# A change to a kernel

A Trainium2 kernel in raw Bass. Each change is traced through the code before it is run; then its result is given, and at the end why.

## The inputs

From the reference program:

~~~python
D_MODEL = 1024
BATCH = 1
SEQ = 256
DEPTH = 1
HEAD_DIM = 128
DSA_HEADS = 4
MOBA_HEADS = 4
IDX_HEADS = 8
IDX_DIM = 64
DSA_TOPK_MAX = 256
MOBA_BLOCK = 256
MOBA_TOPK = 3
D_FF = -(-8 * D_MODEL // 768) * 256
ROPE_THETA = 10000.0
EPS = 1e-6
NEG = -1e30
DSA_Q_BLOCK = 128
MOBA_Q_BLOCK = 32
DSA_W = DSA_HEADS * HEAD_DIM
MOBA_W = MOBA_HEADS * HEAD_DIM
IN_SIZES = (DSA_W, DSA_W, DSA_W, IDX_HEADS * IDX_DIM, IDX_DIM, IDX_HEADS,
            MOBA_W, MOBA_W, MOBA_W, D_MODEL, D_MODEL)
IN_W = sum(IN_SIZES)
N_MOD = 6
DEPTH_2 = 2
N_A_LAYERS = DEPTH_2 // 2
N_B_LAYERS = DEPTH_2 - N_A_LAYERS
D_FF_2 = 2816
CONV_WIDTH = 3
N_HEADS = 16
HEAD_DIM_2 = D_MODEL // N_HEADS
N_KV_GROUPS = 4
HEADS_PER_GROUP = N_HEADS // N_KV_GROUPS
CMP_BLOCK = 32
CMP_STRIDE = 16
CMP_HIDDEN = 4 * HEAD_DIM_2
SEL_BLOCK = 64
N_SELECT = 16
WINDOW = 512
N_BRANCH = 3
N_KV_SLOTS = 6
QUERY_CHUNK = 32
FORCE_SCORE = 1e9
MASK_SCORE = -1e30
_drawn_inputs = setup_inputs
def setup_inputs(seed=0):
    out = dict(first_inputs(seed))
    for name, value in second_inputs(seed + 1).items():
        if name != "x":
            out[name + "_2"] = value
    return out
def setup_inputs(seed=0):
    import zlib
    import numpy as np
    out = dict(_drawn_inputs(seed))
    spreads = {}
    factors = {'g_mix_norm': 3.996,
     'g_ffn_norm': 2.802,
     'g_q_dsa': 8.0,
     'g_k_dsa': 8.0,
     'g_q_moba': 8.0,
     'g_k_moba': 8.0,
     'ffn_norm_2': 4.331,
     'kv_norm_2': 8.0,
     'cmp_pos_2': 3.219,
     'cmp_b1_2': 61.434,
     'k_norm_2': 8.0,
     'q_norm_2': 8.0}
    for name, (base, spread) in spreads.items():
        noise = np.random.default_rng([zlib.crc32(name.encode()), seed]).standard_normal(out[name].shape)
        drawn = base * np.exp(spread * noise) if base else spread * noise
        out[name] = __import__('jax').numpy.asarray(drawn.astype(out[name].dtype))
    for name, factor in factors.items():
        out[name] = (out[name] * factor).astype(out[name].dtype)
    return out
~~~

## The kernel

This version passes the check below. Parts that the changes do not touch are left out, as marked.

~~~python
from contextlib import ExitStack
import numpy as np
import concourse.bass as bass
from concourse import mybir
ALU = mybir.AluOpType
ACT = mybir.ActivationFunctionType
F32 = mybir.dt.float32
F32R = mybir.dt.float32r
BF16 = mybir.dt.bfloat16
AX = mybir.AxisListType
P = 128
T = 256
TT = T // P
D = 1024
KT = D // P
FF = 2816
GC = 256
NJ = FF // GC
UNIT = 2048
RING = 3
EARLY = 6
EARLY_MODS = (2, 0, 3)
FIRST_PAIR = (2, 1, 2, 1, 2)
HD = 128
NH = 4
IH, ID = 8, 64
TOPK = 64
NQ, DH, NG = 16, 64, 4
CB, CS = 32, 16
NC = (T - CB) // CS + 1
# ... lines 31 to 33 left out
HI_SCALE = (IH ** -0.5) * (ID ** -0.5)
C_ID, C_SEL, C_COSH, C_SINH = 0, 128, 256, 512
C_COSI, C_SINI, C_MASK, C_CM, C_CV, C_END = 768, 896, 1024, 1280, 1312, 1344
# ... lines 37 to 44 left out
        for tt in range(TT):
# ... lines 46 to 51 left out
    for tt in range(TT):
# ... lines 53 to 59 left out
THIRD = -1
# ... lines 61 to 64 left out
def make_plan():
    plan, units = [], []
    def add(kind, **a):
        item = dict(a, kind=kind)
        plan.append(item)
        return item
    def lin(stage, chunk, parts, before_evac=()):
        for part in range(parts):
# ... lines 73 to 76 left out
    def tgroup(stage, n, **a):
        return [dict(a, kind="tp", stage=stage, g=g) for g in range(n)]
    def ffn(f, stage, norm, then=None):
# ... lines 80 to 92 left out
    def begin_glu(stage, norm, pair=0, inside=None, frees=None):
# ... lines 94 to 98 left out
    def lin_out(stage, then, inside=()):
        part(stage, 0, 0, 2, inside=inside)
# ... lines 101 to 104 left out
        by_token_tile(stage, 1, 1, 2, between=tgroup("norm", 2, norm=then))
    def nsa_attention():
# ... lines 107 to 111 left out
        def pn(step):
            unit = sum(len(nsa_units(i)) for i in range(step))
            return [dict(kind="tp", stage="pn", g=0, c=unit + n_, step=step, br=br, kt=kt, last=(br, kt) == nsa_units(step)[-1])
                    for n_, (br, kt) in enumerate(nsa_units(step))]
        def one(kind, **a):
# ... lines 117 to 123 stand in the diff
        plan.extend(pair(4) + one("csq") + pn(1))
        plan.extend(pair(5) + one("nsa", c=1) + one("cs", tt=0))
        plan.extend(pair(6) + one("cse", tt=0) + one("cs2", tt=0) + one("cs", tt=1) + pn(2))
# ... lines 127 to 135 left out
        early = one("then split", unit=len(units) + 1 - RING)
# ... lines 137 to 160 left out
    def by_token_tile(stage, chunk, number, parts, between=(), behind=(), last=False):
        u = len(units)
        units.append((stage, chunk, number))
        for tt in range(TT):
# ... lines 165 to 171 left out
    def part(stage, chunk, number, parts, after=(), inside=(), held=False):
        subs = len(inside) if inside else 1
        for q in range(subs):
            add("lin", stage=stage, chunk=chunk, part=number, parts=parts, unit=len(units), sub=q, subs=subs)
            if inside:
                plan.extend(inside[q])
        units.append((stage, chunk, number))
        for a in after:
            plan.extend(a)
        if not held:
            add("then split", unit=len(units) - 1)
    def kvt(c, n):
        return [dict(kind="tp", stage="kvt", g=g, c=c) for g in range(n)]
    def evac(stage, chunk=0):
        return [dict(kind="evac", stage=stage, chunk=chunk)]
    def mod(m, half):
        return [dict(kind="mod", m=m, half=half)]
    def mod_load(m):
        return mod(m, 0) + mod(m, 1)
    def mod_row(m, half):
        return [dict(kind="tp", stage="mrow", g=m, c=half)]
    def mod_rows(m):
        return mod_row(m, 0) + mod_row(m, 1)
    def mod_sum(m):
        return [dict(kind="tp", stage="mod", g=m)]
    def topk(tt, piece):
        return [dict(kind="topk", tt=tt, piece=piece)]
# ... lines 199 to 202 left out
    index = [[dict(kind="ix", tt=tt, pair=pr)] for tt in range(TT) for pr in range(4)]
# ... lines 204 to 206 left out
    xt, xh = ([dict(kind=kind, g=g) for g in range(4)] for kind in ("xt", "xh"))
    mod_a = [dict(kind="mod_a", norm=0, half=half) for half in range(2)]
    plan.extend(mod_load(2) + mod_load(0))
# ... lines 210 to 242 stand in the diff
    part("ba", 0, 0, 1, [evac("bb", 0), mod_row(10, 0), mod(10, 1)])
    part("bb", 1, 0, 1, [mod_sum(9), mod_row(10, 1), evac("ba", 0), evac("bb", 1), tgroup("merged", 4)[:2]])
    add("mod_a", norm=1, half=0)
    by_token_tile("ba", 1, 0, 1, behind=mod(11, 0))
# ... lines 247 to 304 left out
    for item in plan:
# ... lines 306 to 318 left out
    def number(key, n=1):
        count[key] = count.get(key, 0) + n
        return count[key] - n
    raw, issue = {}, []
    unit_raw, pair_after, pi_of = {}, {}, {}
    def transfer(*entry):
        r = number("early") if entry[0] == "mod" and entry[1] in EARLY_MODS else EARLY + number("ring")
        raw[r] = entry
        issue.append(r)
        return r
    last_p = None
    for item in full:
# ... lines 331 to 342 left out
        elif k in ("lin", "evac"):
# ... lines 344 to 382 left out
    find, made = {}, {}
    for item in full:
        k, st = item["kind"], item.get("stage")
# ... lines 386 to 409 left out
    freed = {r: ("raw_done", e[1] + 1) if e[0] == "unit" else ("t_done", find["tg", "mrow", (e[2], e[1])] + 1) for r, e in raw.items()}
# ... lines 411 to 413 left out
PAIRED = ("norm", "normf", "o", "merged")
def two_block_program(nc, A, out):
    plan, units, raws, issue, unit_raw, find, pair_after, freed = make_plan()
    def rows(w):
        return w.rearrange("(k p) n -> p k n", p=P)
    w_mod, w_in = rows(A["w_mod"][0]), rows(A["w_in"][0])
# ... lines 420 to 425 left out
        stage, c, part = units[u]
        ks = slice(4 * part, 4 * part + 4)
        if stage in in_at:
# ... lines 429 to 432 left out
        if stage in plain:
# ... lines 434 to 449 left out
    with ExitStack() as ctx:
# ... lines 451 to 453 left out
        def sem(name):
            if name not in sems:
                sems[name] = ctx.enter_context(nc.semaphore(name))
            return sems[name]
        raw = sb("raw_ring", [RING, UNIT])
        w_hi = sb("w_hi_ring", [RING, UNIT], F32R)
        w_lo = sb("w_lo_ring", [RING, UNIT], F32R)
        h_hi = sb("h_hi", [KT, T], F32R)
        h_lo = sb("h_lo", [KT, T], F32R)
# ... lines 463 to 469 left out
        const = sb("const", [C_END])
# ... lines 471 to 479 left out
        rstd = sb("rstd", [TT])
# ... lines 481 to 492 left out
        arena = sb("arena", [arena_size])
        used = [0]
        def carve(*shape):
            n = int(np.prod(shape))
            v = arena[:, used[0]:used[0] + n]
            used[0] += n
            assert used[0] <= arena_size, (used[0], arena_size)
            if len(shape) == 1:
                return v
            names = "abcd"[:len(shape)]
            return v.rearrange(f"p ({' '.join(names)}) -> p {' '.join(names)}",
                               **{k: s for k, s in zip(names[1:], shape[1:])})
        s_s = carve(2, T)
        p_s = carve(2, T)
        pt_s = carve(2, T)
# ... lines 508 to 521 left out
        b_row = arena[:, 0:D]
        acc = carve(2, 512)
        pq = carve(TT, 512)
# ... lines 525 to 530 stand in the diff
        wi = carve(TT, IH)
        rl = carve(2, T)
        early = [v.rearrange("p (k n) -> p k n", k=4) for v in
# ... lines 534 to 552 left out
        hc = carve(256)
# ... lines 554 to 562 left out
        kc = carve(2, DH)
        kc_bd = carve(NG, 2, 16)
        v_bd = carve(NG, 256)
        gn = carve(TT, 48)
        q_n = carve(8, T)
        pqn = kv_d_flat[:, 0:1024].rearrange("p (t n) -> p t n", t=TT)
        pc_s = carve(16, 16)
        pc = carve(NQ, 32)
        pc_t = arena[:, 0:TT * 512].rearrange("p (t g q) -> p t g q", t=TT, g=NG)
# ... lines 572 to 577 stand in the diff
        def mask_of(item):
            if item["b"] == "dsa":
                return mask_d[:, item["tt"], 0:P * (item["tt"] + 1)]
            return const[:, C_MASK + P * (1 - item["tt"]):C_MASK + 2 * P]
        def wait_group(eng, tg):
            eng.wait_ge(sem(f"t_free{tg % 2}"), tg // 2 + 1)
        def wait_operand(eng, made):
            if made[0] == "xh":
                eng.wait_ge(sem("xh_done"), made[1] + 1)
            else:
                wait_group(eng, made[1])
# ... lines 589 to 591 left out
        def wait_pair(eng, pi):
            eng.wait_ge(sem(f"pair_free{pair_no(pi)}"), pair_after[pi])
        def wait_product(eng, stage, chunk):
            eng.wait_ge(sem("unit_used"), find["unit", stage, chunk] + 1)
# ... lines 596 to 616 left out
            def step(self, ins):
                self(ins)
                self.wait()
# ... lines 620 to 623 left out
        def _(sp):
# ... lines 625 to 632 left out
            sp.dma_start(const[:, 0:C_COSH], A["const"][:, 0:C_COSH]).then_inc(sem("const_full"), 16)
            sp.dma_start(rows2[0:8, :], A["c"].rearrange("a (r q) -> (a r) q", q=P)).then_inc(sem("c_full"), 16)
            sp.dma_start(rows2[8:56, :], A["b_mod"].rearrange("a (r q) -> (a r) q", q=P)).then_inc(sem("c_full"), 16)
# ... lines 636 to 642 left out
            while at < len(issue):
                r = issue[at]
                if r in loops:
# ... lines 646 to 648 left out
                    with sp.Fori(0, turns) as i:
                        for h in range(2):
                            for q in range(3):
                                rr = r + 3 * h + q
                                sp.wait_ge(sem("raw_done"), raws[rr - RING][1] + 1 + i * 6)
                                slot = rr % RING
                                if q < 2:
                                    src = gu[:, 4 * q:4 * q + 4, :, bass.ds((i * 2 + (first + 1 + h)) * GC, GC)]
                                else:
                                    src = down[f][:, bass.ds((i * 2 + (first + h)) * 2, 2), :]
                                fill(slot, UNIT, src)
                    at += 6 * turns
                    continue
                at += 1
                if r < EARLY:
                    _, m, hf_ = raws[r]
                    sp.dma_start(early[r], w_mod[:, 4 * hf_:4 * hf_ + 4, 512 * m:512 * m + 512]).then_inc(sem(f"early_full{r}"), 16)
                    continue
                if r >= RING + EARLY:
                    name, value = freed[r - RING]
                    sp.wait_ge(sem(name), value)
                if raws[r][0] == "mod":
                    _, m, hf_ = raws[r]
                    src, words = w_mod[:, 4 * hf_:4 * hf_ + 4, 512 * m:512 * m + 512], UNIT
# ... lines 673 to 727 left out
        def _(act):
# ... lines 729 to 742 left out
                    act.wait_ge(sem("unit_used"), gate)
# ... lines 744 to 746 left out
            for item in plan:
# ... lines 748 to 761 left out
                        act.wait_ge(sem("rstd_ready"), n)
# ... lines 763 to 770 left out
                if k == "xh":
# ... lines 772 to 774 left out
                    if g >= 2:
                        act.wait_ge(sem("xh_done"), g - 1)
                    for kk in range(2):
                        c = 2 * g + kk
                        ins = act.activation(hf[:, kk, T * (g % 2):T * (g % 2) + T], bank[2 + g][:, kk * T:(kk + 1) * T], ACT.Identity,
                                             scale=mod_s[:, 0, c:c + 1], bias=modc[:, 0, c:c + 1])
                    ins.then_inc(sem("hi_t"), 1)
# ... lines 782 to 793 stand in the diff
                    free = sem(f"t_free{tg % 2}")
                    if st == "norm":
                        col = {2: 16, 3: 48, 4: 24, 5: 64, 6: 32, 7: 56, 8: 40}[item["norm"]]
                        for kk in range(2):
                            ins = act.activation(h_hi[:, 2 * g + kk, :], b[:, kk * T:(kk + 1) * T], ACT.Copy,
                                                 scale=cols1[:, col + 2 * g + kk:col + 2 * g + kk + 1])
# ... lines 800 to 809 left out
                    elif st in ("o", "merged"):
                        kt = 2 * g
                        act.activation(h_hi[:, kt:kt + 2, :].rearrange("p a b -> p (a b)"), b[:, :], ACT.Copy)\
                           .then_inc(sem("hi_t"), 1)
                    elif st in ("qb", "kb", "qa", "ka"):
                        dst = (q_t if st[0] == "q" else k_t)[:, 2 * g:2 * g + 2, :].rearrange("p a b -> p (a b)")
                        act.activation(dst, b[:, :], ACT.Copy).then_inc(free, 1)
                    elif st == "mrow" and item["c"] == 0:
# ... lines 818 to 823 stand in the diff
                    elif st == "ki":
                        act.activation(ki_t, b[:, 0:T], ACT.Copy).then_inc(free, 1)
                    elif st == "kvt" and item["c"] == 0:
# ... lines 827 to 829 left out
                        act.activation(x2[64:128, s_, g0:g0 + 2, 0:T - 1], bv[64:128, :, 1:T], ACT.Copy)\
                           .then_inc(free, 1)
# ... lines 832 to 864 left out
                if k == "evac":
# ... lines 866 to 872 left out
                    if st in ("qi", "qb", "kb", "qa", "ka"):
                        if item["rope"]:
                            act.wait_ge(sem("rope_done"), item["rope"])
                        for tt in range(TT):
                            ins = act.activation(pq[:, tt, :], b[tt][:, :], ACT.Copy)
                        if st != "qi":
                            for tt in range(TT):
# ... lines 880 to 888 stand in the diff
                        for tt in range(TT):
                            ins = act.activation(v_s[:, tt, :], b[tt][:, :], ACT.Copy)
                        ins.then_inc(free, 1)
                    elif st in ("ga", "gb"):
# ... lines 893 to 898 stand in the diff
                        ins.then_inc(free, 1) if tt else tick(ins)
                    elif st == "kv" and c == 0:
                        act.wait_ge(sem("rstd_ready"), 6)
# ... lines 902 to 907 left out
                        ins.then_inc(free, 1)
                    elif st == "kv":
                        if c == 2:
                            act.wait_ge(sem("kd_done"), 1)
                        for tt in range(TT):
                            act.activation(kp[:, tt, :], b[tt][:, 0:256], ACT.Copy, scale=rstd[:, tt:tt + 1])
                            act.activation(junk[:, tt * 256:(tt + 1) * 256], b[tt][:, 0:256], ACT.Square, scale=rstd[:, tt:tt + 1])
                            ins = act.activation(vn_s[:, c - 1, tt, :], b[tt][:, 256:512], ACT.Copy, scale=rstd[:, tt:tt + 1])
                        ins.then_inc(free, 1)
# ... lines 917 to 926 stand in the diff
                            act.wait_ge(sem("qss_ready"), item["nq"])
                            act.wait_ge(sem("t_done"), find["tg", "qn", (0, 1)] + 1)
# ... lines 929 to 932 left out
                        ins.then_inc(free, 1)
                if k == "qss":
                    wait_pair(act, find["pi", "qg", 1])
# ... lines 936 to 949 left out
                        act.wait_ge(sem("t_done"), find["tg", "p", it - 2] + 1)
                    act.activation(p_s[:, it % 2, 0:n], s_s[:, it % 2, 0:n], ACT.Exp, scale=-1.0,
                                   bias=mn[:, it:it + 1], accum_out=sm[:, it:it + 1]).then_inc(sem("exp_done"), 1)
                if k == "sigmoid":
                    act.wait_ge(sem("o_ready"), 2 * NH * TT)
                    act.dma_start(b_row[0:1, :], A["b_mod"][0:1, 5 * D:6 * D]).then_inc(sem("b_row_full"), 16)
# ... lines 956 to 971 left out
                        act.wait_ge(sem("t_done"), find["tg", "step", step - 2] + 1)
# ... lines 973 to 985 left out
                    act.wait_ge(sem("unit_used"), item["unit"] + 1)
# ... lines 987 to 991 left out
                        act.wait_ge(sem("rstd_ready"), 4)
                    act.wait_ge(sem("unit_used"), item["unit"] + 1)
# ... lines 994 to 997 left out
                    act.wait_ge(sem("t_done"), item["tg"] + 1)
                    act.activation(v_t[:, 2 * item["j"]:2 * item["j"] + 2, 2:2 + T],
                                   bank[6 + item["tg"] % 2][:, :].rearrange("p (a t) -> p a t", a=2), ACT.Copy)\
                       .then_inc(sem(f"t_free{item['tg'] % 2}"), 1)
# ... lines 1002 to 1004 left out
                        act.wait_ge(sem("rstd_ready"), item["norm"] + 1)
                    def step(jb, i=None):
                        two = lambda a: 0 if i is None else a * 2 * i
                        def next_split(q):
                            u = item["unit"] + (2 + 3 * (jb - 1) if jb else 0) + q + RING
                            if u >= len(units) or u < item["have"]:
                                return
                            split_at(u)
                        def split_at(u):
                            act.wait_ge(sem(f"raw_full{unit_raw[u] % RING}"), 32 * turn(unit_raw[u]) + two(32))
                            act.wait_ge(sem("unit_used"), u - RING + 1 + two(3))
                            act.activation(w_hi[:, u % RING, :], raw[:, unit_raw[u] % RING, :], ACT.Copy)\
                               .then_inc(sem("hi_ready"), 1)
                        qs = [0, 1, 2] if jb else [0, 1]
                        next_split(0)
                        act.wait_ge(sem("unit_used"), item["unit"] + 3 * jb + (1 if jb else 2) + two(3))
                        for tt in range(TT):
                            act.activation(glu_s[:, tt, :], glu_bank(f, jb, tt)[:, 0:GC], ACT.Silu,
                                           scale=rstd[:, tt:tt + 1] if f else 1.0).then_inc(sem("sg_ready"), 1)
                        for q in qs[1:] if jb < NJ - 1 else [1]:
                            next_split(q)
                        tg = item["tg"] + jb
                        act.wait_ge(sem("t_done"), tg + 1 + two(1))
                        act.activation(f_hi[:, jb % 2, :, :].rearrange("p a b -> p (a b)"), bank[6 + tg % 2][:, :],
                                       ACT.Copy).then_inc(sem("hi_t"), 1)
                        if jb == NJ - 1:
                            next_split(2)
# ... lines 1032 to 1047 left out
        def _(dve):
# ... lines 1049 to 1055 left out
            def rope(dst, src, cos, sin, heads, w, done=None):
                n = heads * w
                s3 = src.rearrange("p (h w) -> p h w", h=heads)
                a3 = rope_a[:, 0:n].rearrange("p (h w) -> p h w", h=heads)
                b3 = rope_b[:, 0:n].rearrange("p (h w) -> p h w", h=heads)
                def over(t):
                    return t.unsqueeze(1).to_broadcast([P, heads, t.shape[-1]])
                tick(dve.tensor_tensor(a3, s3, over(cos), ALU.mult))
                tick(dve.tensor_tensor(b3[:, :, 0:w // 2], s3[:, :, w // 2:w], over(sin[:, 0:w // 2]), ALU.mult))
                tick.step(dve.tensor_tensor(b3[:, :, w // 2:w], s3[:, :, 0:w // 2], over(sin[:, w // 2:w]), ALU.mult))
                ins = dve.tensor_tensor(dst, rope_a[:, 0:n], rope_b[:, 0:n], ALU.add)
                tick.step(ins) if done is None else ins.then_inc(sem(done), 1)
# ... lines 1068 to 1085 left out
                    dve.wait_ge(sem("t_done"), find["tg", "kvt", (1, 1)] + 1)
# ... lines 1087 to 1114 left out
            for item in plan:
# ... lines 1116 to 1140 left out
                       .then_inc(sem("xh_done"), 1)
                if k == "scale_x":
                    dve.wait_ge(sem("rstd_ready"), item["norm"] + 1)
# ... lines 1144 to 1146 left out
                if k == "tp":
# ... lines 1148 to 1151 left out
                        dve.wait_ge(sem("t_done"), tg + 1)
# ... lines 1153 to 1156 left out
                        dve.wait_ge(sem("t_done"), tg + 1)
# ... lines 1158 to 1185 left out
                        dve.wait_ge(sem("t_done"), tg + 1)
# ... lines 1187 to 1194 left out
                        dve.wait_ge(sem("t_done"), tg + 1)
                        dve.tensor_copy(pt_s[:, item["it"] % 2, 0:n], b[:, 0:n]).then_inc(free, 1)
                    if st == "pn" and item["c"] % 2:
                        dve.wait_ge(sem("t_done"), tg + 1)
                        if item["c"] >= 8:
                            dve.wait_ge(sem("nv_done"), slot_step(item["c"] - 8) + 1)
                        dve.tensor_copy(pt_n[:, item["c"] % 8, :], b[:, :]).then_inc(free, 1)
                if k == "conv":
                    wait_group(dve, find["glu tg", item["g"]])
                    dve.wait_ge(sem("v_t_ready"), 1)
                    for kt in (2 * item["g"], 2 * item["g"] + 1):
                        cw = [cols1[:, 72 + 8 * w + kt:73 + 8 * w + kt] for w in range(3)]
                        cv = cv_t[:, kt, :]
# ... lines 1208 to 1213 stand in the diff
                    free = sem(f"pair_free{pair_no(pi)}")
                    if st in ("ba", "bb"):
                        dve.wait_ge(sem("sig_ready"), 1)
                        if st == "ba":
                            wait_pair(dve, find["pi", "bb", c])
# ... lines 1219 to 1234 left out
                            dve.wait_ge(sem("tables_full"), 16)
# ... lines 1236 to 1249 left out
                        dve.wait_ge(sem("t_done"), find["tg", before, 1] + 1)
# ... lines 1251 to 1259 left out
                    elif st == "qi":
                        wait_pair(dve, pi)
                        dve.wait_ge(sem("tables_full"), 16)
# ... lines 1263 to 1277 stand in the diff
                            dve.wait_ge(sem("small_full"), 16 * 4)
                            tick.step(dve.tensor_tensor(kg, kgb[:, 0:3, :], kgb[:, 3, :].unsqueeze(1).to_broadcast([P, 3, DH]), ALU.mult))
# ... lines 1280 to 1311 left out
                        dve.scalar_tensor_tensor(sc, rl[:, hh, 0:n], wi[:, item["tt"], h:h + 1], prev, ALU.mult, ALU.add)\
# ... lines 1313 to 1331 left out
                        dve.wait_ge(sem("exp_done"), it - 1)
# ... lines 1333 to 1340 left out
                    dve.tensor_scalar(o1[:, tt, at:at + HD], bank[6 + find["tg", "p", it] % 2][:, T:T + HD], rc[:, it:it + 1], None, ALU.mult)\
# ... lines 1342 to 1346 left out
                if k == "nmax":
# ... lines 1348 to 1355 left out
                    r_ = rqn[:, qt, 4 * g + 2 * half_:4 * g + 2 * half_ + 2].unsqueeze(2).to_broadcast([P, 2, 2])
                    dve.tensor_tensor(mn[:, c:c + 4].rearrange("p (j b) -> p j b", j=2), m, r_, ALU.mult).then_inc(sem("nmax_ready"), 1)
                if k == "nscale":
                    step, half_ = divmod(item["pair"], 2)
                    g, qt = NSA_STEPS[step]
# ... lines 1361 to 1367 stand in the diff
                    tick.step(dve.tensor_tensor(r3, r3, gate, ALU.mult))
                    pv = p_n[:, step % 2, 4 * half_:4 * half_ + 4, 0:n]
                    dve.tensor_tensor(pv, pv, rc[:, c:c + 4].unsqueeze(2).to_broadcast([P, 4, n]), ALU.mult).then_inc(sem("nscale_done"), 1)
# ... lines 1371 to 1397 left out
                        dve.wait_ge(sem("t_done"), find["tg", "pc", (0, 0)] + 1)
# ... lines 1399 to 1436 left out
                    def step(jb, i=None):
                        two = lambda a: 0 if i is None else a * 2 * i
                        def next_lo(q):
                            u = item["unit"] + (2 + 3 * (jb - 1) if jb else 0) + q + RING
                            if u >= len(units) or u < item["have"]:
                                return
                            lo_split(u, unit_raw[u], two)
                        next_lo(0)
                        for tt in range(TT):
                            dve.wait_ge(sem("sg_ready"), 2 * (item["gi"] + jb) + tt + 1 + two(2))
                            dve.scalar_tensor_tensor(glu_a[:, tt, :], glu_bank(f, jb, tt)[:, GC:2 * GC], rstd[:, tt:tt + 1] if f else 1.0,
                                                     glu_s[:, tt, :], ALU.mult, ALU.mult).then_inc(sem("act_ready"), 1)
                        for q in [1, 2] if 0 < jb < NJ - 1 else [1]:
                            next_lo(q)
                        tg = item["tg"] + jb
                        dve.wait_ge(sem("hi_t"), item["hl"] + jb + 1 + two(1))
                        dve.tensor_tensor(f_lo[:, jb % 2, :, :].rearrange("p a b -> p (a b)"), bank[6 + tg % 2][:, :],
                                          f_hi[:, jb % 2, :, :].rearrange("p a b -> p (a b)").bitcast(F32), ALU.subtract)\
                           .then_inc(sem(f"t_free{tg % 2}"), 1)
# ... lines 1456 to 1475 left out
                        dve.wait_ge(sem("unit_used"), body["unit"] + 3 * NJ)
# ... lines 1477 to 1481 left out
        def _(pe):
# ... lines 1483 to 1486 left out
            def three(dst, hi, lo, whi, wlo, start, stop):
                pe.matmul(dst, hi, whi, start=start, stop=False)
                pe.matmul(dst, hi, wlo, start=False, stop=False)
                return pe.matmul(dst, lo, whi, start=False, stop=stop)
# ... lines 1491 to 1513 left out
                ins.then_inc(sem("t_done"), 1)
            for item in plan:
# ... lines 1516 to 1523 left out
                if k == "xt":
# ... lines 1525 to 1530 left out
                    for kk in range(2):
                        for tt in range(TT):
# ... lines 1533 to 1538 stand in the diff
                    pe.wait_ge(sem("raw_done"), u + 1)
                    b = [bank[2 * pair_no(pi) + tt] for tt in range(TT)]
                    if part == 0 and sub == 0:
                        if item["pair_before"]:
                            pe.wait_ge(sem(f"pair_free{pair_no(pi)}"), item["pair_before"])
# ... lines 1544 to 1548 left out
                    if st == "cm":
# ... lines 1550 to 1553 left out
                        for kk in range(8):
                            kt = 8 * part + kk
                            wv = [r_[:, u % RING, 256 * kk:256 * kk + 256] for r_ in (w_hi, w_lo)]
# ... lines 1557 to 1566 stand in the diff
                        if kt % 2 == 0 and st == "wo":
                            pe.wait_ge(sem("nout_done"), kt + 2)
                        elif kt % 2 == 0:
                            wait_operand(pe, item["need"][str(kt)])
                        wv = [r_[:, u % RING, n * q:n * q + n] for r_ in (w_hi, w_lo)]
# ... lines 1572 to 1577 left out
                        ins.then_inc(sem("unit_used"), 1)
                    elif "by_tt" in item:
                        ins.then_inc(sem("half_done"), 1)
                if k == "tp":
# ... lines 1582 to 1584 left out
                    if "outputs" in item:
                        pe.wait_ge(sem("o_ready"), item["outputs"])
                    if st == "mrow":
                        pe.wait_ge(sem("c_ready"), 1)
                        hh = item["c"]
                        r = find["raw", g, hh]
                        if r < EARLY:
                            pe.wait_ge(sem(f"early_full{r}"), 16)
                        else:
                            pe.wait_ge(sem(f"raw_full{r % RING}"), 32 * turn(r))
                        wv = early[r] if r < EARLY else raw[:, r % RING, :].rearrange("p (k n) -> p k n", k=4)
                        for kk in range(4):
                            ins = pe.matmul(b[32 * kk:32 * kk + 32, :], c_act[:, 4 * hh + kk, :], wv[:, kk, :], start=True, stop=True)
                    elif st == "mod":
                        wait_group(pe, find["tg", "mrow", (1, g)])
                        a = acc[:, find["of", g] % 2, :]
                        if g // 2 in (2, 5):
                            i5 = g // 2 // 3
                            pe.wait_ge(sem("b_row_full"), 16 * (i5 + 1))
# ... lines 1604 to 1609 left out
                    elif st in ("norm", "normf", "o", "merged"):
# ... lines 1611 to 1619 left out
                        else:
                            wait_pair(pe, find["pi", "ba", g // 2])
# ... lines 1622 to 1626 left out
                    elif st in ("qb", "kb", "qa", "ka", "qi"):
                        pe.wait_ge(sem("rope_done"), ("qi", "qb", "kb", "qa", "ka").index(st) + 1)
                        for kk in range(2):
# ... lines 1630 to 1635 stand in the diff
                            ins = pe.transpose(b[:, tt * P:(tt + 1) * P], kid[:, tt, :], ident)
                    elif st == "cb":
                        wait_pair(pe, find["pi", "cb", g // 2])
# ... lines 1639 to 1670 left out
                        pe.wait_ge(sem("exp_done"), item["it"] + 1)
# ... lines 1672 to 1679 left out
                                               p_n[:, item["step"] % 2, 2 * j + item["br"], item["kt"] * P:(item["kt"] + 1) * P], ident)
                    ins.then_inc(sem("t_done"), 1)
                if k == "ix":
                    n, tt, pr = P * (item["tt"] + 1), item["tt"], item["pair"]
                    if item["n"]:
                        pe.wait_ge(sem("rl_ready"), 2 * item["n"])
                    for hh in range(2):
                        r_ = slice(64 * hh, 64 * hh + 64)
                        ins = pe.matmul(bank[4 + hh][:, 0:n], qi_t[r_, pr, tt * P:(tt + 1) * P], ki_t[r_, 0:n], start=True, stop=True)
                    ins.then_inc(sem("ix_done"), 1)
                if k == "qk":
# ... lines 1691 to 1784 left out
                        ins.then_inc(sem("unit_used"), 1)
                if k == "gp":
                    ins = glu_unit(item["unit"], item["half"], item["need"] if item["j"] == 0 else None, pair=item["j"] % 2)
                    ins.then_inc(sem("unit_used"), 1)
# ... lines 1789 to 1792 left out
                    def step(jb, i=None):
                        two = lambda a: 0 if i is None else a * 2 * i
                        u = item["unit"] + (2 + 3 * (jb - 1) if jb else 0)
                        if jb == 0:
                            glu_unit(u + 1, 1, item["need"], pair=FIRST_PAIR[f]).then_inc(sem("unit_used"), 1)
                            return
                        glu_unit(u, 0, None, two).then_inc(sem("unit_used"), 1)
                        if jb == 1:
                            glu_transposes(item["tg"], item["gi"])
                        glu_unit(u + 1, 1, None, two).then_inc(sem("unit_used"), 1)
                        u += 2
                        tg = item["tg"] + jb - 1
                        pe.wait_ge(sem("raw_done"), u + 1 + two(3))
                        pe.wait_ge(sem(f"t_free{tg % 2}"), tg // 2 + 1 + (0 if i is None else i))
                        fb = (jb - 1) % 2
                        for kk in range(2):
                            for tt in range(TT):
                                for nb in range(2):
                                    ins = down_product(u, fb, kk, nb, tt, jb == 1 and kk == 0, False)
                            if jb == NJ - 1 and kk == 0:
                                glu_transposes(item["tg"] + jb, item["gi"] + jb)
                        ins.then_inc(sem("unit_used"), 1)
                        if jb < NJ - 1:
                            glu_transposes(item["tg"] + jb, item["gi"] + jb, two, 0 if i is None else i)
# ... lines 1817 to 1839 left out
def kernel(**inputs):
# ... lines 1841 to 1846 left out
    for name in _INS:
        a = _np.ascontiguousarray(inputs[name])
        arrays[f"in_{name}_dram"] = a
        args[name] = nc.dram_tensor(f"in_{name}_dram", a.shape, _mybir.dt.from_np(a.dtype), kind="ExternalInput").ap()
    arrays["const_dram"] = constant_table()
    args["const"] = nc.dram_tensor("const_dram", (P, C_END), F32, kind="ExternalInput").ap()
# ... lines 1853 to 1856 left out
~~~

## The check

Each version is built for the chip and then run in the instruction-level simulator with its race detector on. The run must end, and the outputs must be finite and agree with the reference within bounds. A version can fail by a data race, a semaphore race, a deadlock, NaN or inf, wrong values, a read of memory that it has not written, or a refusal by the build. The simulator fills memory that was never written with NaN and refuses most reads of bytes that still belong to an earlier tile.

## Change 1, to the kernel above

~~~diff
--- before.py
+++ after.py
@@ -117,7 +117,7 @@
             return [dict(a, kind=kind)]
         def pc(tt):
             return one("tp", stage="pc", g=0, c=tt, tt=tt)
-        part("gn", 0, 0, 1, [evac("gn")], [tgroup("qn", 2, c=0), []])
+        part("gn", 0, 0, 1, [evac("gn"), tgroup("qn", 2, c=0)[:1], one("tp", stage="gnt", g=0), tgroup("qn", 2, c=0)[1:]])
         part("qg", 1, 0, 2, inside=[one("nsa", c=0) + pair(-1), pair(0)])
         part("qg", 1, 1, 2, [pn(0), evac("qg", 1)], [pair(1), pair(2)], held=True)
         plan.extend(pair(3) + tgroup("qn", 2, c=1) + one("qss"))
@@ -210,33 +210,33 @@
     plan.extend(mod_rows(2) + xt[:2] + mod_sum(2) + xt[2:] + mod_rows(0) + mod_sum(0) + mod_a[:1])
     add("then split", unit=-RING)
     plan.extend(xh[:2] + mod_load(3) + mod_load(1) + mod_rows(3))
-    part("qi", 0, 0, 2, [mod_sum(1), mod_a[1:], [dict(kind="then split", unit=1 - RING)], xh[2:]],
+    part("qi", 0, 0, 2, [mod_sum(1), [dict(kind="warm", times=10)], mod_a[1:], [dict(kind="then split", unit=1 - RING)], xh[2:]],
          [mod_sum(3) + mod_row(1, 0), mod_row(1, 1)])
-    part("qi", 0, 1, 2, [evac("qi"), mod(4, 0)])
-    part("ki", 0, 0, 1, [mod_row(4, 0), evac("ki"), mod(4, 1)])
-    part("qb", 0, 0, 2, [mod_row(4, 1), tgroup("ki", 1), mod(5, 0)])
-    part("qb", 0, 1, 2, [mod_sum(4), tgroup("qi", 2), mod_row(5, 0), evac("qb"), mod(5, 1)])
-    part("kb", 0, 0, 2, [mod_row(5, 1), mod(6, 0)])
-    part("kb", 0, 1, 2, [mod_sum(5), tgroup("qb", 2), mod_row(6, 0), evac("kb"), mod(6, 1)], [index[0], [], index[1], index[2]])
-    part("vb", 0, 0, 2, [mod_row(6, 1)], [index[3], [], index[4], index[5]])
-    part("vb", 0, 1, 2, [mod_sum(6), tgroup("kb", 2), evac("vb")], [index[6], [], index[7], []])
+    part("qi", 0, 1, 2, [evac("qi")])
+    part("ki", 0, 0, 1, [evac("ki")])
+    part("qb", 0, 0, 2, [[dict(kind="kir")]], [[dict(kind="tp", stage="kiu", g=0)], []])
+    part("qb", 0, 1, 2, [tgroup("qi", 2), evac("qb"), tgroup("ki", 1)])
+    part("kb", 0, 0, 2)
+    part("kb", 0, 1, 2, [tgroup("qb", 2), evac("kb")], [index[0], [], index[1], index[2]])
+    part("vb", 0, 0, 2, [], [index[3], [], index[4], index[5]])
+    part("vb", 0, 1, 2, [tgroup("kb", 2), evac("vb"), mod(6, 0)], [index[6], [], index[7], []])
     steps = attention([dict(b="moba", h=h, tt=tt) for h in range(NH) for tt in range(TT)])
     inside = spread(steps, 4)
-    part("ga", 0, 0, 2, [topk(0, 0)], inside[0])
-    part("ga", 0, 1, 2, [evac("ga"), topk(0, 1)], inside[1])
-    part("ga", 1, 0, 2, [topk(0, 2)], inside[2])
-    part("ga", 1, 1, 2, [evac("ga", 1), topk(0, 3), mod(7, 0)], inside[3])
-    part("qa", 0, 0, 2, [mod_row(7, 0), mod(7, 1), topk(1, 0)])
-    part("qa", 0, 1, 2, [mod_row(7, 1), evac("qa"), mod(8, 0)])
-    part("ka", 0, 0, 2, [mod_sum(7), mod_row(8, 0), mod(8, 1), topk(1, 1)])
-    part("ka", 0, 1, 2, [tgroup("qa", 2), mod_row(8, 1), evac("ka"), mod(9, 0)])
-    part("va", 0, 0, 2, [mod_sum(8), mod_row(9, 0), mod(9, 1), topk(1, 2)])
-    part("va", 0, 1, 2, [tgroup("ka", 2), mod_row(9, 1), evac("va"), topk(1, 3)])
+    part("ga", 0, 0, 2, [mod_row(6, 0), topk(0, 0), mod(6, 1)], inside[0])
+    part("ga", 0, 1, 2, [mod_row(6, 1), evac("ga"), topk(0, 1), mod(7, 0)], inside[1])
+    part("ga", 1, 0, 2, [mod_sum(6), mod_row(7, 0), topk(0, 2), mod(7, 1)], inside[2])
+    part("ga", 1, 1, 2, [mod_row(7, 1), evac("ga", 1), topk(0, 3), mod(4, 0)], inside[3])
+    part("qa", 0, 0, 2, [mod_sum(7), mod_row(4, 0), mod(4, 1), topk(1, 0)])
+    part("qa", 0, 1, 2, [mod_row(4, 1), evac("qa"), mod(5, 0)])
+    part("ka", 0, 0, 2, [mod_sum(4), mod_row(5, 0), mod(5, 1), topk(1, 1)])
+    part("ka", 0, 1, 2, [tgroup("qa", 2), mod_row(5, 1), evac("ka"), mod(8, 0)])
+    part("va", 0, 0, 2, [mod_sum(5), mod_row(8, 0), mod(8, 1), topk(1, 2)])
+    part("va", 0, 1, 2, [tgroup("ka", 2), mod_row(8, 1), evac("va"), topk(1, 3)])
     steps = attention([dict(b="dsa", h=h, tt=tt) for h in range(NH) for tt in range(TT)])
     inside = spread(steps, 3)
-    part("gb", 0, 0, 2, [], inside[0])
-    part("gb", 0, 1, 2, [evac("gb")], inside[1])
-    part("gb", 1, 0, 2, [tgroup("o", 4)[:2]], inside[2])
+    part("gb", 0, 0, 2, [mod_sum(8), mod(9, 0)], inside[0])
+    part("gb", 0, 1, 2, [mod_row(9, 0), evac("gb"), mod(9, 1)], inside[1])
+    part("gb", 1, 0, 2, [mod_row(9, 1), tgroup("o", 4)[:2]], inside[2])
     part("gb", 1, 1, 2, [evac("gb", 1), tgroup("o", 4)[2:]])
     add("sigmoid")
     part("bb", 0, 0, 1, [mod(10, 0)])
@@ -525,6 +525,7 @@
         early_at.append(used[0])
         ro = carve(TT, 512)
         score = carve(TT, T)
+        kiw_t = pt_s[:, 0, :]
         mask_d = carve(TT, T)
         kiw = carve(TT, 72)
         kid = carve(TT, P)
@@ -572,6 +573,7 @@
         small = carve(64)
         mx = small[:, 48:56].rearrange("p (a b) -> p a b", a=2)
         rqp = carve(TT, NQ)
+        gn_t = carve(T)
         ident = const[:, C_ID:C_ID + P]
         sel = const[:, C_SEL:C_SEL + P]
         bank = [ctx.enter_context(nc.psum_tensor(f"bank{b}", [P, 512], F32)) for b in range(8)]
@@ -782,12 +784,11 @@
                 if k == "xh" and g == 1:
                     for i, g in enumerate(("g_q_dsa", "g_k_dsa", "g_q_moba", "g_k_moba")):
                         act.dma_start(gains[:, i, :], A[g].to_broadcast([P, HD])).then_inc(sem("gains_full"), 16)
-                    act.dma_start(b_row[0:1, :], A["b_mod"][0:1, 2 * D:3 * D]).then_inc(sem("b_row_full"), 16)
                     act.dma_start(const[:, C_COSH:], A["const"][:, C_COSH:]).then_inc(sem("tables_full"), 16)
                 if k == "tp":
                     st, tg, g = item["stage"], item["tg"], item["g"]
                     b = bank[6 + tg % 2]
-                    if st in PAIRED or st in ("qi", "qb", "kb", "qa", "ka", "ki", "kvt", "qn", "hc", "kc", "pc") or \
+                    if st in PAIRED or st in ("qi", "qb", "kb", "qa", "ka", "ki", "kiu", "gnt", "kvt", "qn", "hc", "kc", "pc") or \
                             (st == "mrow" and item["c"] == 0) or \
                             (st == "p" and item["it"] % 2 == 0) or (st == "pn" and item["c"] % 2 == 0):
                         act.wait_ge(sem("t_done"), tg + 1)
@@ -818,6 +819,14 @@
                         if item["of"] >= 2:
                             act.wait_ge(sem("t_done"), find["sum of", item["of"] - 2] + 1)
                         act.activation(acc[:, item["of"] % 2, :], b[:, :], ACT.Copy).then_inc(free, 1)
+                    elif st == "kiu":
+                        act.activation(kiw[:, :, :], b[:, 0:2 * P].rearrange("p (t n) -> p t n", t=TT)[:, :, 0:72], ACT.Copy)\
+                           .then_inc(free, 1)
+                    elif st == "gnt":
+                        act.wait_ge(sem("rstd_ready"), 8)
+                        for tt in range(TT):
+                            ins = act.activation(gn[:, tt, :], b[:, P * tt:P * tt + 48], ACT.Sigmoid, scale=rstd[:, tt:tt + 1])
+                        ins.then_inc(free, 1)
                     elif st == "qi":
                         act.activation(qi_t[:, 2 * g:2 * g + 2, :].rearrange("p a b -> p (a b)"), b[:, :], ACT.Copy)\
                            .then_inc(free, 1)
@@ -880,9 +889,7 @@
                                 ins = act.activation(junk[:, tt * 512:(tt + 1) * 512], b[tt][:, :], ACT.Square)
                         ins.then_inc(free, 1)
                     elif st == "ki":
-                        for tt in range(TT):
-                            ins = act.activation(kiw[:, tt, :], b[tt][:, 0:72], ACT.Copy)
-                        ins.then_inc(free, 1)
+                        act.activation(kiw_t[0:72, :], b[0][0:72, 0:T], ACT.Copy).then_inc(free, 1)
                     elif st in ("va", "vb"):
                         if st == "va":
                             act.wait_ge(sem("pv_done"), 8)
@@ -893,6 +900,10 @@
                         for tt in range(TT):
                             ins = act.activation(sig[:, tt, 0 if st == "ga" else 1, 512 * c:512 * c + 512], b[tt][:, :], ACT.Copy)
                         ins.then_inc(free, 1)
+                        if st == "ga" and c:
+                            act.wait_ge(sem("exp_done"), NH * TT)
+                            act.wait_ge(sem("t_done"), find["tg", "p", NH * TT - 1] + 1)
+                            act.dma_start(b_row[0:1, :], A["b_mod"][0:1, 2 * D:3 * D]).then_inc(sem("b_row_full"), 16)
                     elif st == "cb":
                         for tt in range(TT) if "tt" not in item else [item["tt"]]:
                             ins = act.activation(b_s[:, tt, 512 * c:512 * c + 512], b[tt][:, :], ACT.Copy, scale=rstd[:, tt:tt + 1])
@@ -917,10 +928,7 @@
                     elif st == "cm":
                         act.activation(hc[0:60], b[0][0:60, 0:256], ACT.Gelu_apprx_tanh).then_inc(free, 1)
                     elif st == "gn":
-                        act.wait_ge(sem("rstd_ready"), 8)
-                        for tt in range(TT):
-                            ins = act.activation(gn[:, tt, :], b[tt][:, 0:48], ACT.Sigmoid, scale=rstd[:, tt:tt + 1])
-                        ins.then_inc(free, 1)
+                        act.activation(gn_t[0:48, :], b[0][0:48, 0:T], ACT.Copy).then_inc(free, 1)
                     elif st == "qg":
                         act.wait_ge(sem("rstd_ready"), 8)
                         if c:
@@ -1208,6 +1216,15 @@
                         tick.step(dve.tensor_scalar(cv, v_t[:, kt, 0:T], cw[0], None, ALU.mult))
                         tick.step(dve.scalar_tensor_tensor(cv, v_t[:, kt, 1:1 + T], cw[1], cv, ALU.mult, ALU.add))
                         tick.step(dve.scalar_tensor_tensor(cv, v_t[:, kt, 2:2 + T], cw[2], cv, ALU.mult, ALU.add))
+                if k == "kir":
+                    wait_group(dve, find["tg", "kiu", 0])
+                    dve.wait_ge(sem("tables_full"), 16)
+                    for tt in range(TT):
+                        tick.step(dve.tensor_scalar(wi[:, tt, :], kiw[:, tt, ID:ID + IH], HI_SCALE, None, ALU.mult))
+                        rope(kid[:, tt, 0:ID], kiw[:, tt, 0:ID], const[:, C_COSI + tt * ID:C_COSI + (tt + 1) * ID],
+                             const[:, C_SINI + tt * ID:C_SINI + (tt + 1) * ID], 1, ID)
+                        ins = dve.tensor_copy(kid[:, tt, ID:2 * ID], kid[:, tt, 0:ID])
+                        ins.then_inc(sem("kid_ready"), 1) if tt else tick(ins)
                 if k == "evac":
                     st, c, pi = item["stage"], item["chunk"], item["pi"]
                     b = [bank[2 * pair_no(pi) + tt] for tt in range(TT)]
@@ -1263,15 +1280,6 @@
                         for tt in range(TT):
                             rope(ro[:, tt, :], pq[:, tt, :], const[:, C_COSI + tt * ID:C_COSI + (tt + 1) * ID],
                                  const[:, C_SINI + tt * ID:C_SINI + (tt + 1) * ID], IH, ID, "rope_done" if tt else None)
-                    elif st == "ki":
-                        wait_pair(dve, pi)
-                        dve.wait_ge(sem("tables_full"), 16)
-                        for tt in range(TT):
-                            tick.step(dve.tensor_scalar(wi[:, tt, :], kiw[:, tt, ID:ID + IH], HI_SCALE, None, ALU.mult))
-                            rope(kid[:, tt, 0:ID], kiw[:, tt, 0:ID], const[:, C_COSI + tt * ID:C_COSI + (tt + 1) * ID],
-                                 const[:, C_SINI + tt * ID:C_SINI + (tt + 1) * ID], 1, ID)
-                            ins = dve.tensor_copy(kid[:, tt, ID:2 * ID], kid[:, tt, 0:ID])
-                            ins.then_inc(sem("kid_ready"), 1) if tt else tick(ins)
                     elif st == "kv" and c:
                         wait_pair(dve, pi)
                         if c == 1:
@@ -1361,7 +1369,7 @@
                     n, c = P * (qt + 1), 16 + 8 * step + 4 * half_
                     dve.wait_ge(sem("nexp_done"), item["pair"] + 1)
                     if item["pair"] == 0:
-                        wait_pair(dve, find["pi", "gn", 0])
+                        wait_group(dve, find["tg", "gnt", 0])
                     tick.step(dve.reciprocal(rc[:, c:c + 4], sm[:, c:c + 4]))
                     gate = gn[:, qt, :].rearrange("p (h j) -> p h j", j=3)[:, 4 * g + 2 * half_:4 * g + 2 * half_ + 2, 1:3]
                     r3 = rc[:, c:c + 4].rearrange("p (j b) -> p j b", j=2)
@@ -1533,6 +1541,10 @@
                             at = (2 * g + kk) * P
                             ins = pe.transpose(bank[2 + g][:, kk * T + tt * P:kk * T + (tt + 1) * P], o1[:, tt, at:at + P], ident)
                     ins.then_inc(sem("xt_done"), 1)
+                if k == "warm":
+                    pe.wait_ge(sem("xh_done"), 2)
+                    for _ in range(item["times"]):
+                        pe.matmul(bank[2][:, 0:256], ident, const[:, 0:256], start=True, stop=True)
                 if k == "lin":
                     st, c, part, u, pi = item["stage"], item["chunk"], item["part"], item["unit"], item["pi"]
                     sub, subs = item.get("sub", 0), item.get("subs", 1)
@@ -1557,10 +1569,19 @@
                             ins = three(b[0][0:60, 0:256], blocks[c][0][:, kt, :], blocks[c][1][:, kt, :], wv[0], wv[1], False, kt == 15)
                         ins.then_inc(sem("unit_used"), 1)
                         continue
-                    n = {"ki": 72, "gn": 48}.get(st, 512)
+                    if st in ("ki", "gn"):
+                        n = {"ki": 72, "gn": 48}[st]
+                        for kt in range(KT):
+                            if kt % 2 == 0:
+                                wait_operand(pe, item["need"][str(kt)])
+                            whi, wlo = [r_[:, u % RING, n * kt:n * kt + n] for r_ in (w_hi, w_lo)]
+                            ins = three(b[0][0:n, 0:T], whi, wlo, h_hi[:, kt, :], h_lo[:, kt, :], kt == 0, kt == KT - 1)
+                        ins.then_inc(sem("unit_used"), 1)
+                        continue
+                    n = 512
                     k0 = {"ba": 4, "bb": 0}.get(st, 4 * part)
-                    kts = range(KT) if n < 512 else range(k0, k0 + 4)
-                    single = st in ("ki", "gn", "ba", "bb")
+                    kts = range(k0, k0 + 4)
+                    single = st in ("ba", "bb")
                     for q, kt in enumerate(kts):
                         if "by_tt" not in item and q * subs // len(kts) != sub:
                             continue
@@ -1630,6 +1651,11 @@
                             for tt in range(TT):
                                 at = (2 * g + kk) * P
                                 ins = pe.transpose(b[:, kk * T + tt * P:kk * T + (tt + 1) * P], ro[:, tt, at:at + P], ident)
+                    elif st in ("kiu", "gnt"):
+                        n, src, of = (72, kiw_t, "ki") if st == "kiu" else (48, gn_t, "gn")
+                        wait_pair(pe, find["pi", of, 0])
+                        for tt in range(TT):
+                            ins = pe.transpose(b[:, tt * P:tt * P + n], src[0:n, tt * P:(tt + 1) * P], ident[0:n, 0:n])
                     elif st == "ki":
                         pe.wait_ge(sem("kid_ready"), 1)
                         for tt in range(TT):
~~~

### Trace

1. The hunks, in order.
 - `part("gn", ...)`: no `inside`; order is evac gn, qn g=0, new group `gnt`, qn g=1.
 - Plan: a `warm` item; mods 4 to 9 move; `kiu` (PE and ACT) and `kir` (DVE) replace the DVE half of the ki evacuation.
 - `kiw_t = pt_s[:, 0, :]` aliases 256 words; `gn_t = carve(T)` adds 256 words.
 - The `b_row` DMA for 2D:3D moves from xh g=1 to the evacuation of ga chunk 1.
 - ACT gains `kiu` and `gnt` copies; the ki and gn evacuations copy 72 and 48 partitions of `b[0]`.
 - DVE: the ki branch becomes `kir`; `nscale` waits on group `gnt`.
 - PE: ten warm matmuls into bank 2; ki and gn produce transposed products; `kiu`/`gnt` transposes.

2. Warm. It writes `bank[2][:, 0:256]`, where xt g=0 lies (`bank[2 + g]`). Could xh still be reading it? xh g=0 reads bank 2 on ACT, which increments `hi_t`; DVE raises `xh_done`, and the printed ACT wait `g - 1` for g=2 shows one count per g. Warm waits `xh_done` 2, so g=0 and g=1 are complete. Remaining xh items (g=2, 3) read banks 4 and 5. The operands are `ident` and `const[:, 0:256]`, both F32, within `0:C_COSH`, which the first const DMA fills; the earlier transposes already consume `ident`, and both halves come from one DMA. No deadlock: `xh[:2]` stands earlier in the plan. The write is never read; later products there start with `start=True`, and the Trainium skill's tensor engine page says matmuls complete in program order.

3. The ki product. `three(b[0][0:72, 0:T], whi, wlo, h_hi[:, kt, :], h_lo[:, kt, :], ...)` maps to whi·h_hi, whi·h_lo, wlo·h_hi: the same three terms, transposed. The stationary slice is [128, 72], the moving one [128, 256], the output 72×256, 1 KiB in a bank. Slices are 72·kt: kt=0 gives 0:72, kt=3 216:288, kt=7 504:576, matching the old layout. Only kt=0's first matmul starts, only kt=7's last stops. `continue` skips the later `unit_used`, but the branch increments it itself. Neither ki nor gn is split now, so subs=1 and one increment occurs. gn uses 48·kt, ending at 384.

4. The ki evacuation. ACT writes `kiw_t[0:72, :]`, then increments the pair's `free` once, as before. Are `pt_s` bytes in use? They first serve moba, planned after vb. If an early mod buffer overlapped them, its PE reads precede the ki product on the same engine, and the evacuation follows that product. `kiu` on PE does `wait_pair(... "ki", 0)`, then transposes [72,128] against `ident[0:72, 0:72]` into columns 0:72 and 128:200. ACT reads exactly `[:, :, 0:72]` of the two 128-column halves, so no unwritten column is read. The next `pt_s[:, 0]` writer is p it=0 on ACT, behind `t_done` of a later PE group; the reuse is ordered.

5. `kir` waits the `kiu` group and `tables_full`, both written before `kiw` and the tables are read. The removed branch had `wait_pair` and `tables_full`; the group wait replaces the first. Does the reader order hold? Plan: qb sub 0, kiu, qb sub 1, kir, qb part 1, qi group, evac qb, ki group. PE's ki group waits `kid_ready` 1, raised at tt=1 of `kir`, which waits for `kiu` and `tables_full`. No cycle. `rope` is called with no `done`, so the `rope_done` numbering is unchanged. `index[0]` comes later, with `wi` made on DVE itself.

6. The `b_row` move. `b_row = arena[:, 0:D]` covers `s_s` (0:512) and `p_s` (512:1024). ACT waits `exp_done` 8 = NH·TT, so every moba read of `s_s` by Exp and write of `p_s` is finished; `t_done` for p it=7 finishes PE's reads of `p_s`. All moba steps stand in the four ga parts before this evacuation. Readers: mod sums 4 and 5 (g//2 = 2), now after qa 0 0 and va 0 0's predecessors; both wait `b_row_full` 16. The DMA is issued before either is reached, without depending on them.

7. Could DSA overwrite `b_row` too soon? mod_sum(5) follows va part 0; DSA steps begin in gb. The ACT list of groups omits "mod", leaving its drain to DVE behind `t_done`; DVE then reaches the DSA score writes in order, and Exp follows the scores. The second DMA waits `o_ready` 16, after all of DSA, so `b_row_full` 16 cannot be met by the wrong increment.

8. Mods. Sequence now 2, 0, 3, 1, 6, 7, 4, 5, 8, 9, 10, 11. Each has load half 0, row 0, load half 1, row 1, sum. For 6: load after vb, row 0 after ga 0 0, row 1 after ga 0 1, sum after ga 1 0. For 9: load in gb 0 0, rows in gb 0 1 and 1 0, sum in bb 1 0, just before `mod_a` norm=1. Slots use `freed`, recomputed from plan order, and `acc` uses `item["of"] - 2`, also recomputed. Moving the gate sums 4 and 5 later still leaves them before the merge.

9. Transpose banks during attention. pv(it) lands at `bank[6 + find["tg", "p", it] % 2][:, T:T + HD]` after the p copy has already raised `t_free`. Rows now fall between attention parts; could mrow, which writes all 512 columns, hit an unread pv? The printed guard is `if "outputs" in item: pe.wait_ge(sem("o_ready"), item["outputs"])`, placed before the mrow branch and generic over stages. How `outputs` is assigned is left out, so this cannot be decided from the printed lines. It is the largest residue, and no fault is shown.

10. gn. ACT copies `gn_t[0:48, :]`, `gnt` waits that pair, writes columns 0:48 and 128:176, and ACT applies Sigmoid with per-token `rstd` after `rstd_ready` 8: scale is again per partition, as it must be. `nscale` waits the `gnt` group release, which follows both Sigmoids. qn keeps g=0 and g=1. `gn_t` adds 1 KiB; the arena's size is left out, so its assert cannot be added up.

11. Legality: transposes go PSUM-ward with F32 operands at partition 0, ACT reads PSUM and writes SBUF, no GpSimd or DMA touches PSUM. `warm` and `kir` have handlers on one engine each.

12. Weighing. No certain fault appears. The riskiest new access is the `b_row` DMA over `s_s`/`p_s`, closed by `act.wait_ge(sem("t_done"), find["tg", "p", NH * TT - 1] + 1)` with the `exp_done` wait. The unseen `outputs` rule and arena size are the remaining doubts. The forecast is a pass.

Verdict before the run: it passes the check (chance of passing: 77 in 100).

### Result

The version failed with a data race.

~~~text
RaceCondition: Single-core race (core 0)
READ(arena) without proper synchronization with prior op WRITE(arena) which is Activation instruction #46, but this READ is only synchronized with Activation instructions through #40.
Prior Instruction I-1086 : ACT Activation wait:S[t_done]>=16 out=[dt.float32@arena_set+6656:[[20168, 128], [1, 256]]] in=[dt.float32@bank7_set:[[512, 128], [1, 256]], 0, 1, 0] func=ActivationFunctionType.Copy  update:S[t_free1]++1
Current Instruction I-4786 :  PE Matmult out=[dt.float32@bank4_set:[[512, 128], [1, 128]]] in=[dt.float32@arena_set+6656:[[20168, 64], [1, 128]], dt.float32@arena_set+5632:[[20168, 64], [1, 128]]] start_tensor_calc=True stop_tensor_calc=True tile_size=(64, 128) tile_position=(0, 0) 
~~~

## Trying a fix

The message pairs ACT's I-1086, which copies bank 7 to arena+6656 after `t_done` 16 and raises `t_free1`, with PE's I-4786, a 64-partition matmul into bank 4. These are the `ki` copy into `ki_t` and the first `ix` product. `ix` has no wait on either operand's copy; it relied on later transpose groups waiting for the bank. The changed plan puts `tgroup("ki", 1)` after `evac("qb")` and leaves no group before `index[0]`. ACT #46 is the `ki` copy; #42 to #45 are likely the four of `evac("qb")`, #41 is qi g=1 and #40 is qi g=0, the release that the ki group waited for. A repair must make the first `ix` wait for the ki group's release; the new order can stay.

~~~diff
--- before.py
+++ after.py
@@ -1710,4 +1710,6 @@
                     if item["n"]:
                         pe.wait_ge(sem("rl_ready"), 2 * item["n"])
+                    else:
+                        wait_group(pe, find["tg", "ki", 0])
                     for hh in range(2):
                         r_ = slice(64 * hh, 64 * hh + 64)
~~~

Group 15 gives `t_free1` 8, raised only by the `ki` copy. ACT runs both qi copies before it, so one wait covers `ki_t` and all of `qi_t`, and later `ix` items follow on PE. No cycle arises: the copy needs only the ki transposes, planned earlier, and the next group of that bank comes after the wait. No space is added. The doubts are the first item's `n` being 0, and a second fault among the moved mod rows, the attention banks or the NSA part. Chance of passing: 68 in 100.

The patched version deadlocked.

~~~text
DeadlockException: Deadlock detected!
simulate(): machine quiescent with 18 timeline(s) still parked — deadlock:
  core 0 I-1164: parked on SemWait { wait: SyncWait { sync_type: semaphore, id: 112, ant_name: Some("t_done"), wait_mode: sem_ge_imm, wait_value: Some(22), wait_reg: None }, receive_overhead_ns: 4 }
  core 0 I-2776: parked on SemWait { wait: SyncWait { sync_type: semaphore, id: 129, ant_name: Some("hi_ready"), wait_mode: sem_ge_imm, wait_value: Some(13), wait_reg: None }, receive_overhead_ns: 7 }
  core 0 I-2778: parked on DeviceAcquire { device: Engine { engine: DVE, component: WAIT_STAGE }, role: OTHER, parts: DeviceParts { mask: 65535, mode: 0 } }
  core 0 I-4961: parked on SemWait { wait: SyncWait { sync_type: semaphore, id: 147, ant_name: Some("o_ready"), wait_mode: sem_ge_imm, wait_value: Some(1), wait_reg: None }, receive_overhead_ns: 12 }
[cut]
~~~

### A second try, on top of the first

The first try stands: the race is gone and a deadlock that it hid shows. The message, cut after four entries, has waits for `t_done` 22, `hi_ready` 13 and `o_ready` 1. The kb groups end at `t_done` 20, so 21 is likely moba's first `p` and 22 `mod_row(6, 0)`, which change 1 put behind ga 0 0. Its `outputs`, likely 1, holds PE; ACT waits for that row before it splits unit 12 (`hi_ready` 13), and DVE waits for that split before the scaling that likely raises `o_ready`. A repair must plan no mod group inside an attention. Delaying only rows would starve the three-slot ring, so whole mods 6, 7, 8 move before moba, and the loads and rows of 9 between the attentions, where 4 and 5 stand. Rows of 7 and 9 and sums 6 and 8 are the same slip.

~~~diff
--- before.py
+++ after.py
@@ -213,29 +213,29 @@
     part("qi", 0, 0, 2, [mod_sum(1), [dict(kind="warm", times=10)], mod_a[1:], [dict(kind="then split", unit=1 - RING)], xh[2:]],
          [mod_sum(3) + mod_row(1, 0), mod_row(1, 1)])
-    part("qi", 0, 1, 2, [evac("qi")])
-    part("ki", 0, 0, 1, [evac("ki")])
-    part("qb", 0, 0, 2, [[dict(kind="kir")]], [[dict(kind="tp", stage="kiu", g=0)], []])
-    part("qb", 0, 1, 2, [tgroup("qi", 2), evac("qb"), tgroup("ki", 1)])
-    part("kb", 0, 0, 2)
-    part("kb", 0, 1, 2, [tgroup("qb", 2), evac("kb")], [index[0], [], index[1], index[2]])
-    part("vb", 0, 0, 2, [], [index[3], [], index[4], index[5]])
-    part("vb", 0, 1, 2, [tgroup("kb", 2), evac("vb"), mod(6, 0)], [index[6], [], index[7], []])
+    part("qi", 0, 1, 2, [evac("qi"), mod(6, 0)])
+    part("ki", 0, 0, 1, [mod_row(6, 0), evac("ki"), mod(6, 1)])
+    part("qb", 0, 0, 2, [[dict(kind="kir")], mod_row(6, 1), mod(7, 0)], [[dict(kind="tp", stage="kiu", g=0)], []])
+    part("qb", 0, 1, 2, [mod_sum(6), tgroup("qi", 2), mod_row(7, 0), evac("qb"), tgroup("ki", 1), mod(7, 1)])
+    part("kb", 0, 0, 2, [mod_row(7, 1), mod(8, 0)])
+    part("kb", 0, 1, 2, [mod_sum(7), tgroup("qb", 2), mod_row(8, 0), evac("kb"), mod(8, 1)], [index[0], [], index[1], index[2]])
+    part("vb", 0, 0, 2, [mod_row(8, 1)], [index[3], [], index[4], index[5]])
+    part("vb", 0, 1, 2, [mod_sum(8), tgroup("kb", 2), evac("vb")], [index[6], [], index[7], []])
     steps = attention([dict(b="moba", h=h, tt=tt) for h in range(NH) for tt in range(TT)])
     inside = spread(steps, 4)
-    part("ga", 0, 0, 2, [mod_row(6, 0), topk(0, 0), mod(6, 1)], inside[0])
-    part("ga", 0, 1, 2, [mod_row(6, 1), evac("ga"), topk(0, 1), mod(7, 0)], inside[1])
-    part("ga", 1, 0, 2, [mod_sum(6), mod_row(7, 0), topk(0, 2), mod(7, 1)], inside[2])
-    part("ga", 1, 1, 2, [mod_row(7, 1), evac("ga", 1), topk(0, 3), mod(4, 0)], inside[3])
-    part("qa", 0, 0, 2, [mod_sum(7), mod_row(4, 0), mod(4, 1), topk(1, 0)])
+    part("ga", 0, 0, 2, [topk(0, 0)], inside[0])
+    part("ga", 0, 1, 2, [evac("ga"), topk(0, 1)], inside[1])
+    part("ga", 1, 0, 2, [topk(0, 2)], inside[2])
+    part("ga", 1, 1, 2, [evac("ga", 1), topk(0, 3), mod(4, 0)], inside[3])
+    part("qa", 0, 0, 2, [mod_row(4, 0), mod(4, 1), topk(1, 0)])
     part("qa", 0, 1, 2, [mod_row(4, 1), evac("qa"), mod(5, 0)])
     part("ka", 0, 0, 2, [mod_sum(4), mod_row(5, 0), mod(5, 1), topk(1, 1)])
-    part("ka", 0, 1, 2, [tgroup("qa", 2), mod_row(5, 1), evac("ka"), mod(8, 0)])
-    part("va", 0, 0, 2, [mod_sum(5), mod_row(8, 0), mod(8, 1), topk(1, 2)])
-    part("va", 0, 1, 2, [tgroup("ka", 2), mod_row(8, 1), evac("va"), topk(1, 3)])
+    part("ka", 0, 1, 2, [tgroup("qa", 2), mod_row(5, 1), evac("ka"), mod(9, 0)])
+    part("va", 0, 0, 2, [mod_sum(5), mod_row(9, 0), mod(9, 1), topk(1, 2)])
+    part("va", 0, 1, 2, [tgroup("ka", 2), mod_row(9, 1), evac("va"), topk(1, 3)])
     steps = attention([dict(b="dsa", h=h, tt=tt) for h in range(NH) for tt in range(TT)])
     inside = spread(steps, 3)
-    part("gb", 0, 0, 2, [mod_sum(8), mod(9, 0)], inside[0])
-    part("gb", 0, 1, 2, [mod_row(9, 0), evac("gb"), mod(9, 1)], inside[1])
-    part("gb", 1, 0, 2, [mod_row(9, 1), tgroup("o", 4)[:2]], inside[2])
+    part("gb", 0, 0, 2, [], inside[0])
+    part("gb", 0, 1, 2, [evac("gb")], inside[1])
+    part("gb", 1, 0, 2, [tgroup("o", 4)[:2]], inside[2])
     part("gb", 1, 1, 2, [evac("gb", 1), tgroup("o", 4)[2:]])
     add("sigmoid")
~~~

Loads, rows and sums return to the places that worked before the change, under other numbers, so no group waits for an output planned later and the ring keeps its order. Mods 4 and 5 still follow the late `b_row` DMA; both sums precede DSA. The new key for the first `ix` stays valid. Risks are a left-out rule tied to a mod's number, the earlier sums 7 and 8, and a further fault in the NSA part, where `gnt` splits the qn groups. Chance of passing: 66 in 100.

The patched version passed the check.

The run confirms both cures together; the patched version was not run on a chip, and no run tried the plan hunks alone. The wait is no surplus: `mod_row(7, 1)`, the only group between ki and `index[0]`, uses the other bank. The first try's "the new order can stay" holds for the race alone: the deadlock was met with that order. "Rows of 7 and 9" is too wide: `mod_row(7, 1)` and `mod_row(9, 1)` follow the last `inside`. "A repair must plan no mod group inside an attention" is stricter than the rule: a group there is safe if every engine can reach what its waits need, and no run tried another placement. The `outputs` reading is a guess. Given up: mod work inside the attentions, and groups before moba free of mods.

## Why change 1 failed

In the `ix` branch, `if item["n"]:` guards the only wait, so the first item waited for nothing. Before the change, the sum of mod 4, two qi groups and two rows of mod 5 stood between ki and `index[0]`. Likely bank reuse, through `t_free`, ordered the copy there; that wait's lines are left out.

The deciding rule is in the message and in the Trainium skill's architecture page: engines synchronise only through semaphores, and unsynchronised access is a real hazard. A chip could read stale `ki_t`, though the kb matmuls in between may hide it (not run).

The second fault has another rule: a wait on one engine must not need work that the plan gives to a second engine behind something which needs what the waiting engine does only after that wait. The earlier plan kept mod groups out of both attentions, which protected it if the reading of `outputs` is right.

The trace in hindsight. Step 5 went wrong: "`index[0]` comes later, with `wi` made on DVE itself." It checked the DVE operand and took plan position for order between PE's reads and ACT's copies. Asking which group after ki reuses bank 7 before `index[0]` would have found none. Evac qb gives no cover either: ACT meets it before the ki copy.

Step 6 also misplaces the readers: `mod_sum(4)` follows ka part 0 and `mod_sum(5)` follows va part 0. Its conclusion is unaffected. Step 8's "Each has load half 0, row 0, load half 1, row 1, sum" is false for mods 2, 0, 3 and 1, whose `mod_load` places both halves before the rows; neither fault rests on it.

Step 9 quoted the wait on `o_ready` and asked only whether it guards an unread product. It did not ask whether DVE can reach the output that the row waits for; "no fault is shown" stopped one question short of the deadlock. Its rule is left out, so the printed lines gave a doubt and no proof. Step 12 names the `outputs` rule and the arena size as "the remaining doubts"; the order between the `ki` copy and the first `ix` was another, and it was the first to fail. The patched version keeps `warm`, `kiu`, `kir`, `gnt` and the late `b_row` DMA, and it passed.

To carry over. When a change moves or removes transpose groups, list each consumer of a group's SBUF copy and find the wait that orders it; where none is explicit, check whether a later reuse of the same bank had been supplying it. For each group moved in, check that every engine can reach what its waits need.
